# A change to a kernel

A Trainium2 kernel in Tile for eight cores. Each change is traced through the code before it is run; then its result is given, and at the end why.

## The inputs

From the reference program:

~~~python
D_MODEL = 1024
BATCH = 1
SEQ = 512
DEPTH = 2
GRID_W = 64
CTX_LEN = 256
EPS = 1e-6
F_MIN = 1e-6
A_HEAD_DIM = 128
A_HEADS = D_MODEL // (2 * A_HEAD_DIM)
A_WIDTH = A_HEADS * A_HEAD_DIM
HGRN_CHUNK = 64
B_GROUPS = 4
B_WIDTH = D_MODEL - A_WIDTH
B_GROUP_DIM = B_WIDTH // B_GROUPS
B_CHUNK = 128
EV_IN = 5 * A_WIDTH + 2 * B_WIDTH
C_WIDTH = D_MODEL // 4
C_GROUPS = 4
C_GROUP_DIM = C_WIDTH // C_GROUPS
MLA_V_DIM = 128
MLA_HEADS = (D_MODEL - C_WIDTH) // MLA_V_DIM
MLA_NOPE = 128
MLA_ROPE = 64
MLA_QK = MLA_NOPE + MLA_ROPE
Q_LORA = 384
KV_LORA = 256
OD_IN = C_WIDTH + Q_LORA + KV_LORA + MLA_ROPE
ROPE_THETA = 10000.0
ATTN_BLOCK = 128
D_FF = 2816
CONV_W = 3
kernel_name = 'hybrid_flow_backbone'
~~~

The reference program's inputs, by name, type and shape, before any split over the cores:

~~~text
x: bfloat16 [1, 512, 1024]
c: bfloat16 [1, 1024]
ctx: bfloat16 [1, 256, 1024]
c_ctx: bfloat16 [1024]
ada_w: bfloat16 [2, 1024, 6144]
ada_b: bfloat16 [2, 6144]
norm_mix_w: bfloat16 [2, 1024]
norm_ffn_w: bfloat16 [2, 1024]
ev_w_in: bfloat16 [1, 1024, 3584]
ev_lb_logits: bfloat16 [1, 2, 512]
ev_onorm_w: bfloat16 [1, 128]
ev_vnorm_w: bfloat16 [1, 4, 128]
ev_ws: bfloat16 [1, 4, 128, 128]
ev_bs: bfloat16 [1, 4, 128]
ev_w_out: bfloat16 [1, 1024, 1024]
od_w_in: bfloat16 [1, 1024, 960]
od_qa_norm_w: bfloat16 [1, 384]
od_w_qb: bfloat16 [1, 384, 1152]
od_kva_norm_w: bfloat16 [1, 256]
od_w_kvb: bfloat16 [1, 256, 1536]
od_q_norm_w: bfloat16 [1, 192]
od_k_norm_w: bfloat16 [1, 192]
od_w_out: bfloat16 [1, 1024, 1024]
ffn_w_up: bfloat16 [2, 1024, 5632]
ffn_conv_w: bfloat16 [2, 3, 2816]
ffn_conv_b: bfloat16 [2, 2816]
ffn_w_down: bfloat16 [2, 2816, 1024]
~~~

## The kernel

This version passes the check below. Parts that the changes do not touch are left out, as marked.

~~~python
import numpy as np
import ml_dtypes
from concourse import mybir, bass
import concourse.tile as tile
from concourse.kernels.custom_comms.mesh import tile_mesh_allgather_device, tile_mesh_alltoall_device
BF = mybir.dt.bfloat16
F32 = mybir.dt.float32
HF = mybir.dt.float16
U16 = mybir.dt.uint16
ALU = mybir.AluOpType
AF = mybir.ActivationFunctionType
AX = mybir.AxisListType
RG = [list(range(8))]
EPS = 1e-6
Z0 = float(np.log(1e-6 / (1.0 - 1e-6)))
# ... lines 16 to 24 left out
def _consts():
    eye = np.eye(128)
    core = np.stack([eye[::-1] if r & 1 else eye for r in range(8)])
    c64 = np.arange(64)
    ang = 2 * np.pi * np.outer(c64, c64) / 64
    cc = np.kron(np.eye(2), np.cos(ang)) / 8.0
    sc = -np.kron(np.eye(2), np.sin(ang)) / 8.0
    shared = np.stack([eye, cc, sc], axis=1)
    toks = np.concatenate([_own(r, 32) for r in range(8)])
    dft = np.zeros((8, 64, 8, 128))
    inv = 10000.0 ** (-np.arange(0, 32, 2, dtype=np.float32) / 32)
    rope = np.zeros((8, 64, 2, 64), np.float32)
    for r in range(8):
        own = _own(r, 32)
        a = 2 * np.pi * (np.outer(toks, own) % 512) / 512
        both = np.concatenate([np.cos(a), np.sin(a)], axis=1) / np.sqrt(512.0)
        dft[r] = both.reshape(8, 64, 128).transpose(1, 0, 2)
# ... lines 42 to 49 left out
    for h in LEVELS[1:]:
        masks.append((s // (2 * h) == u // (2 * h)) & (s % (2 * h) < h) & (u % (2 * h) >= h))
    masks.append((s // 8 == u // 8) & (s <= u))
    masks = np.stack(masks, axis=1).astype(np.uint16)
    return _bf(core), shared.reshape(128, 384).astype(np.float16), dft.reshape(8, 64, 1024).astype(np.float16), rope.reshape(8, 64, 128), masks
def kernel(tc, ins, outs, dbg=None):
    nc = tc.nc
    V, S, G, T, D = nc.vector, nc.scalar, nc.gpsimd, nc.tensor, nc.sync
    core_np, shared_np, dft_np, rope_np, mask_np = _consts()
    c_core = nc.inline_tensor(core_np, name="c_core")
    c_shared = nc.inline_tensor(shared_np, name="c_shared")
    c_dft = nc.inline_tensor(dft_np, name="c_dft")
    c_rope = nc.inline_tensor(rope_np, name="c_rope")
    c_mask = nc.inline_tensor(mask_np, name="c_mask")
    pid = nc.sync.snap(nc.sync.partition_id())
    dirv = nc.sync.snap(pid & 1)
    hd = nc.s_assert_within(nc.sync.snap(pid >> 1), 0, 3, skip_runtime_bounds_check_because="partition id is below 8")
    ds = bass.ds
    with tc.tile_pool(name="w", bufs=1) as W, tc.tile_pool(name="ps", bufs=7, space=bass.MemoryType.PSUM) as PS:
        evac_n = [0]
        early_cm = tc.tile_pool(name="early", bufs=1)
        E_ = early_cm.__enter__()
        pools = {"E": E_, "W": W}
        EARLY = set("xo adaA wz wq wv masks wsn wsA vnw scanm sT hT zc qT L kT c Vt uT gv Qt Kt Dc KtT wsT bsr vh msv rsv ysrc ms rsx abr rt rt2 Pmt vcl se Pb Sx".split())
# ... lines 74 to 80 stand in the diff
            if name in WTAG:
                return W.tile(shape, dt, name=name, tag=WTAG[name])
            if name in MTAG:
                return pools["M"].tile(shape, dt, name=name, tag=MTAG[name])
            return pools.get("M", W).tile(shape, dt, name=name)
        def ps(shape, dt=F32):
            return PS.tile(shape, dt, name="ps", tag="ps", padded_shape=None)
        pw_ = tc.tile_pool(name="pw", bufs=1, space=bass.MemoryType.PSUM)
        PW = pw_.__enter__()
        wps = PW.tile([128, 512], F32, name="wps")
        wrm = W.tile([128, 512], BF, name="wrm")
        nc.vector.memset(wrm[:], 0.5)
        def warm(n):
            for _ in range(n):
                T.matmul(wps[:], wrm[:, 0:128], wrm[:], start=True, stop=True)
        def psf(n, parts=128):
            t = PS.tile([128, 512], F32, name="ps", tag="ps")
            return t[0:parts, 0:n]
        SETS = {"E": "natural_log_exp_and_others", "S": "silu_and_others", "G": "gelu_apprx_tanh_and_others"}
        GROUP = {AF.Ln: "E", AF.Exp: "E", AF.Silu: "S", AF.Gelu_apprx_tanh: "G"}
# ... lines 101 to 110 left out
        def act(out, in_, func, **kw):
            table(GROUP[func])
            i = S.activation(out, in_, func, **kw)
            after(i, tbl["pre"])
            tbl["uses"].append(i)
            return i
        def rsq(out, in_):
            act(out, in_, AF.Ln, bias=epst[0:in_.shape[0], 0:1])
            act(out, out, AF.Exp, scale=-0.5)
        def copy(out, in_):
            evac_n[0] += 1
            if evac_n[0] % 2:
                V.tensor_copy(out, in_)
            else:
                S.copy(out, in_)
        def gated(dma, gate):
            if gate is not None:
                tc.add_manual_dep(dma.ins, gate.ins.name, mybir.DependencyInfo(mybir.DependencyClass.Sync, mybir.DependencyReason.DATA), reason="load after exchange")
            return dma
        def load(shape, dt, name, src, gate=None):
            t = sb(shape, dt, name)
            gated(D.dma_start(out=t[:], in_=src), gate)
# ... lines 133 to 137 left out
        def row_loads(dst, base, items, gate=None):
            n0 = 0
            for key, ap, n in items:
                if len(ap.shape) == 2:
                    ap = ap.flatten()
                gated(D.dma_start(out=dst[n0:n0 + n, :], in_=ap.rearrange("(r f) -> r f", f=128)), gate)
# ... lines 144 to 150 left out
        for i in range(6):
            if i < 2:
                src = ins["ctx"][0][ds((i + dira * (1 - 2 * i)) * 128, 128), :]
            else:
                j = i - 2
                src = ins["x"][0][ds((j + dira * (3 - 2 * j)) * 128, 128), :]
            t = sb([128, 1024], BF, f"xch{i}")
            xch.append((t, src))
        row_loads(rt, 0, (("c", ins["c"][0], 8), ("cc", ins["c_ctx"][:], 8)))
        shared = load([128, 3, 128], HF, "shared", c_shared[:, :].rearrange("p (a b) -> p a b", a=3))
        ident = shared[:, 0, :]
        adaA = load([128, 8, 256], BF, "adaA", ada0[:, :, ds(pid * 256, 256)])
        for t, src in xch:
            S.dma_start(out=t[:], in_=src)
        xch = [t for t, _ in xch]
        Pmt = load([128, 128], BF, "Pmt", c_core[ds(pid, 1), :, :].rearrange("o p b -> (o p) b"))
        Pm = Pmt[:]
        D.dma_start(out=rt[16:32, :], in_=ins["norm_mix_w"][:, :].flatten().rearrange("(r f) -> r f", f=128))
        D.dma_start(out=rt[32:48, :], in_=ins["norm_ffn_w"][:, :].flatten().rearrange("(r f) -> r f", f=128))
# ... lines 170 to 172 left out
        def load_ffn(l, gate=None, gate_dn=None):
            up = ins["ffn_w_up"][l].rearrange("(k p) c -> p k c", p=128)
            wup = sb([128, 8, 704], BF, f"wup{l}")
            gated(D.dma_start(out=wup[:, :, 0:FF], in_=up[:, :, ds(pid * FF, FF)]), gate)
            gated(D.dma_start(out=wup[:, :, FF:2 * FF], in_=up[:, :, ds(pid * FF + 2816, FF)]), gate)
            wdn = sb([128, 3, 1024], BF, f"wdn{l}")
            dn = ins["ffn_w_down"][l]
            for f, (o, m) in enumerate(FCH):
                gated(D.dma_start(out=wdn[0:m, f, :], in_=dn[ds(pid * FF + o, m), :]), gate_dn or gate)
            return wup, wdn
        ffw = [None, None]
        epst = sb([128, 1], F32, "epst")
        V.memset(epst[:], EPS)
# ... lines 186 to 192 left out
        pt = psf(16)
        T.matmul(pt, rt[0:16, :], ident[0:16, 0:16], start=True, stop=True)
        V.tensor_copy(vec[:, 0:16], pt)
        scT = sb([128, 16], HF, "scT")
        def silu_e(out, x_, t_, mul):
            act(t_, x_, AF.Exp, scale=-1.0)
            act(t_, t_, AF.Ln, bias=1.0)
            act(t_, t_, AF.Exp, scale=-1.0)
# ... lines 201 to 205 left out
        def vcol(key):
            o, n = rows[key]
            return vec[:, o:o + n]
        def ada_mm(src, nch, name):
            p = psf(nch * 2)
            for m in range(nch):
                for k in range(8):
                    T.matmul(p[:, 2 * m:2 * m + 2], src[:, k, m * 128:(m + 1) * 128], scT[:, k::8], start=(k == 0), stop=(k == 7))
# ... lines 214 to 218 left out
        tile_mesh_allgather_device(tc, mA[:].rearrange("p r a b -> p r (a b)"), mA_s[:].rearrange("p a b -> p (a b)"), "R p f -> S p R f", replica_groups=RG)
        scanm = sb([128, 6, 128], BF, "scanm")
        G.memset(scanm[:], 1.0)
        G.memset(scanm[:, :, 0:1], 0.0)
        QL = [sb([128, 6, 128], HF if i < 4 else F32, f"QL{i}") for i in range(5)]
        KL = [sb([128, 6, 128], HF if i < 4 else F32, f"KL{i}") for i in range(5)]
        for i in range(4):
            G.memset(QL[i][:], 0.0)
            G.memset(KL[i][:], 0.0)
        sT = sb([128, 6, 128], HF, "sT")
        G.memset(sT[:], 0.0)
# ... lines 230 to 232 left out
        for i in range(6):
            sqj = E_.tile([128, 1024], BF, name="sqj", tag="sqj", bufs=2)
            if i % 2 == 0:
                S.activation(sqj[:], xch[i][:], AF.Square, scale=1.0 / 32, accum_out=ms[:, i:i + 1])
            else:
                V.tensor_tensor_reduce(sqj[:], xch[i][:], xch[i][:], 1.0 / 1024, 0.0, ALU.mult, ALU.add, ms[:, i:i + 1])
            if i % 2:
                rsq(rsx[:, i - 1:i + 1], ms[:, i - 1:i + 1])
                for j in (i - 1, i):
                    p = sb([128, 128], HF, f"Pr{j}")
                    V.tensor_scalar(p[:], Pm, rsx[:, j:j + 1], None, ALU.mult)
                    Pr.append(p)
        pt = psf(48)
        T.matmul(pt, rt[:], ident[0:48, 0:48], start=True, stop=True)
        V.tensor_copy(vec[:, 16:48], pt[:, 16:48])
        pt = psf(96)
        T.matmul(pt, abr[:], ident[0:96, 0:96], start=True, stop=True)
        abT = sb([128, 96], F32, "abT")
        V.tensor_copy(abT[:], pt)
        nm, nf = vcol("nm"), vcol("nf")
        def bc2(ap, n):
            return ap.unsqueeze(2).to_broadcast([128, ap.shape[1], n])
        mAv = mA[:].rearrange("p r a b -> p (r a) b")
        mod0 = sb([128, 48, 2], F32, "mod0")
        gateA = V.tensor_tensor(mod0[:, 0:16, :], mAv, bc2(abT[:, 0:16], 2), ALU.add)
        wz = load([128, 8, 128], BF, "wz", win[:, :, ds((dirv + 2) * 512 + hd * 128, 128)], gateA)
        wq = load([128, 8, 128], BF, "wq", win[:, :, ds(hd * 128, 128)], gateA)
        wv = sb([128, 8, 384], BF, "wv")
        gated(D.dma_start(out=wv[:, :, 0:128], in_=win[:, :, ds(hd * 128 + 512, 128)]), gateA)
        xo = sb([96, 1024], BF, "xo")
        gated(D.dma_start(out=xo[0:32, :], in_=ins["x"][0][ds(pid * 32, 32), :]), gateA)
        gated(D.dma_start(out=xo[32:64, :], in_=ins["x"][0][ds(480 - pid * 32, 32), :]), gateA)
        gated(D.dma_start(out=xo[64:80, :], in_=ins["ctx"][0][ds(pid * 16, 16), :]), gateA)
        gated(D.dma_start(out=xo[80:96, :], in_=ins["ctx"][0][ds(240 - pid * 16, 16), :]), gateA)
        masks = load([128, 4, 128], U16, "masks", c_mask[:, :, :], gateA)
        for j, off in ((1, 2560), (2, 3072)):
            gated(D.dma_start(out=wv[:, :, j * 128:(j + 1) * 128], in_=win[:, :, ds(hd * 128 + off, 128)]), gateA)
        wsA = sb([128, 129], BF, "wsA")
        wsn = load([128, 128], BF, "wsn", ins["ev_ws"][0][ds(hd, 1), :, :].rearrange("o t s -> (o t) s"), gateA)
        gated(D.dma_start(out=wsA[:, 128:129], in_=ins["ev_bs"][0][ds(hd, 1), :].rearrange("o t -> t o")), gateA)
        vnw = load([128, 128], BF, "vnw", ins["ev_vnorm_w"][0][ds(hd, 1), :].to_broadcast([128, 128]), gateA)
        row_loads(rt2, 48, (("on", ins["ev_onorm_w"][0], 1), ("qa", ins["od_qa_norm_w"][0], 3),
# ... lines 275 to 278 left out
        gated(D.dma_start(out=adaB[:, :, 0:512], in_=ada0[:, :, ds(pid * 512 + 2048, 512)]), gateA)
        gated(D.dma_start(out=adaB[:, :, 512:1280], in_=ada1[:, :, ds(pid * 768, 768)]), gateA)
        wo0 = load([128, 8, 1024], BF, "wo0", ins["ev_w_out"][0].rearrange("(k p) c -> p k c", p=128), gateA)
        crow = sb([8, FF], BF, "crow")
        for l in range(2):
            gated(D.dma_start(out=crow[4 * l:4 * l + 3, :], in_=ins["ffn_conv_w"][l][:, ds(pid * FF, FF)]), gateA)
            gated(D.dma_start(out=crow[4 * l + 3:4 * l + 4, :], in_=ins["ffn_conv_b"][l:l + 1, ds(pid * FF, FF)]), gateA)
        def make_a(mod, j, nw, name):
            a = sb([128, 8, 2], F32, name)
            V.scalar_tensor_tensor(a[:], mod[:, 8 * j:8 * j + 8, :], 1.0, bc2(nw, 2), ALU.add, ALU.mult)
# ... lines 289 to 291 left out
        for (c0, c1, v) in ((0, 2, 1), (2, 6, 0)):
            for k in range(8):
# ... lines 294 to 298 left out
                if k % 2:
                    S.activation(o, p, AF.Identity, scale=a1_0[:, k, v:v + 1], bias=mod0[:, k, v:v + 1])
# ... lines 301 to 377 left out
        for tl, srcq, sc, eng in ((QL[4], qT, -1.0, V), (KL[4], kT, 1.0, G)):
            E = E_.tile([128, 768], F32, name="Ed", tag="df", bufs=3)
# ... lines 380 to 424 left out
        for i in range(5):
# ... lines 426 to 432 left out
            G.tensor_copy(s2[:], s[:])
            Sbf.append(s2)
        for li in (3, 2, 1, 0, 4):
            for hf in range(2):
# ... lines 437 to 441 left out
                if li == 0:
                    S.copy(sT[0:64, 3 * hf:3 * hf + 3, 64:128], pv3[0:64, :, 64:128])
                else:
                    V.copy_predicated(sT[:, 3 * hf:3 * hf + 3, :], masks[:, li - 1:li, :].to_broadcast([128, 3, 128]), pv3)
# ... lines 446 to 451 left out
        S.copy(wsA[:, 0:128], pw)
# ... lines 453 to 457 left out
        S.copy(wsT[:], pw[:, 0:128])
        S.copy(bsr[:], pw[0:1, 128:256])
# ... lines 460 to 462 left out
        for b in range(3):
            sqj = E_.tile([128, 1024], BF, name="sqj", tag="sqj", bufs=2)
            S.activation(sqj[:, 0:128], gv[:, b, :], AF.Square, scale=float(128 ** -0.5), accum_out=msv[:, b:b + 1])
        rsq(rsv[:], msv[:])
# ... lines 467 to 474 left out
        for n, (lo, nn, col, tw) in enumerate(((0, 1, 64, 16), (1, 1, 80, 16), (2, 2, 0, 32), (4, 2, 32, 32))):
# ... lines 476 to 482 left out
            dst = ysrc[:, ::-1, col:col + tw] if n % 2 else ysrc[:, :, col:col + tw]
            (V.tensor_copy if n % 2 else S.copy)(dst, p.rearrange("p (s t) -> p s t", t=tw))
        yr = sb([128, 8, 144], HF, "yr")
        tile_mesh_alltoall_device(tc, yr[:], ysrc[:], "R p S f -> S p R f", replica_groups=RG)
# ... lines 487 to 491 left out
        sgc = W.tile([128, 8, 64], F32, name="nt", tag="nt", bufs=2)[:].rearrange("p a b -> p (a b)")[:, 0:384]
        V.tensor_scalar(sgc, p, -40.0, None, ALU.max)
        silu_e(sg[:], sgc, sg[:], G)
        mB_s = ada_mm(adaB, 10, "mB_s")
        mB = sb([128, 8, 10, 2], F32, "mB")
        tile_mesh_allgather_device(tc, mB[:].rearrange("p r a b -> p r (a b)"), mB_s[:].rearrange("p a b -> p (a b)"), "R p f -> S p R f", replica_groups=RG)
        pt = psf(8)
        T.matmul(pt, rt2[:], ident[0:8, 0:8], start=True, stop=True)
        V.tensor_copy(vec[:, 48:56], pt)
        mod1 = sb([128, 48, 2], F32, "mod1")
        for v in range(2):
            V.tensor_tensor(mod0[:, 16:48, v].rearrange("p (r a) -> p r a", a=4), mB[:, :, 0:4, v], abT[:, 16:48].rearrange("p (r a) -> p r a", a=4), ALU.add)
            gate0 = V.tensor_tensor(mod1[:, :, v].rearrange("p (r a) -> p r a", a=6), mB[:, :, 4:10, v], abT[:, 48:96].rearrange("p (r a) -> p r a", a=6), ALU.add)
# ... lines 505 to 508 left out
        for f, (o, m) in enumerate(FCH):
            p = psf(8)
            T.matmul(p[0:m, :], crow[:, o:o + m], ident[0:8, 0:8], start=True, stop=True)
            t = sb([128, 8], F32, f"cw{f}")
            V.tensor_copy(t[0:m, :], p[0:m, :])
            cw.append(t)
        early_cm.__exit__(None, None, None)
        late_cm = tc.tile_pool(name="late", bufs=1, reuse_waits="tile")
        pools["M"] = late_cm.__enter__()
        def late(t, src, gate=None):
            gated(D.dma_start(out=t[:], in_=src), gate)
            return t
        oA = sb([128, 4, 96], F32, "oA")
        yb = sb([128, 4, 96], HF, "yb")
        yrv = yr[:].rearrange("p (h d) f -> p h d f", d=2)
        V.tensor_tensor(oA[:, :, 0:64], yrv[:, :, 0, 0:64], yrv[:, :, 1, 63::-1], ALU.add)
        V.tensor_tensor(oA[:, :, 64:96], yrv[:, :, 0, 64:96], yrv[:, :, 1, 95:63:-1], ALU.add)
        G.tensor_copy(yb[:, :, 0:32], yrv[:, :, 1, 127:95:-1])
        G.tensor_copy(yb[:, :, 32:64], yrv[:, :, 0, 96:128])
        G.tensor_copy(yb[:, :, 64:80], yrv[:, :, 1, 143:127:-1])
        G.tensor_copy(yb[:, :, 80:96], yrv[:, :, 0, 128:144])
        ffw[0] = load_ffn(0, gate0)
        sqA = sb([128, 384], BF, "sqA")
        oAf = oA[:].rearrange("p a b -> p (a b)")
        S.activation(sqA[:], oAf, AF.Square)
        G.tensor_tensor(sg[:], sg[:], oAf, ALU.mult)
        p = psf(384)
        T.matmul(p, ones128[:], sqA[:], start=True, stop=True)
        rsA = sb([128, 384], F32, "rsA")
        rsq(rsA[:], p)
        ya = sb([128, 4, 96], HF, "ya")
        V.scalar_tensor_tensor(ya[:].rearrange("p a b -> p (a b)"), rsA[:], vcol("on"), sg[:], ALU.mult, ALU.mult)
        if dbg:
            dbg("ya", ya[:]); dbg("yb", yb[:]); dbg("xl0", xl[:])
        def resid(x, p3, g):
            n = x.shape[2]
            nk = x.shape[1]
            t = W.tile([128, 8, 64], F32, name="nt", tag="nt", bufs=2)
            tv = t[:, 0:nk, 0:n]
            V.tensor_tensor(tv, p3, g.unsqueeze(2).to_broadcast([128, nk, n]), ALU.mult)
            V.tensor_tensor(x, x, tv, ALU.add)
        def resid_act(x, p3, g):
            nk, n = x.shape[1], x.shape[2]
            t = W.tile([128, 4, 32], F32, name="nt2", tag="nt2", bufs=2)
            for j in range(nk):
                S.activation(t[:, j, 0:n], p3[:, j, :], AF.Identity, scale=g[:, j:j + 1])
            V.tensor_tensor(x, x, t[:, 0:nk, 0:n], ALU.add)
# ... lines 556 to 567 left out
        def ffn_ag(h, n, name):
            hr = sb([128, 8, 8, n], HF, f"hr{name}")
            tile_mesh_allgather_device(tc, hr[:].rearrange("p r k t -> p r (k t)"), h[:].rearrange("p k t -> p (k t)"), "R p f -> S p R f", replica_groups=RG)
            return hr
        def ffn_up(l, hr, n, hid, first):
# ... lines 573 to 582 left out
            for f, (o, m) in enumerate(FCH):
                pg = up(o, m)
                w = cw[f]
                acc = pools["M"].tile([128, 512], F32, name="acc", tag="acc", bufs=3)
                a = acc[0:m, 0:TT]
                first.append(V.tensor_scalar(a, pg, w[0:m, 4 * l + 1:4 * l + 2], w[0:m, 4 * l + 3:4 * l + 4], ALU.mult, ALU.add))
                V.scalar_tensor_tensor(a[:, 1:TT], pg[:, 0:TT - 1], w[0:m, 4 * l:4 * l + 1], a[:, 1:TT], ALU.mult, ALU.add)
                V.scalar_tensor_tensor(a[:, 0:TT - 1], pg[:, 1:TT], w[0:m, 4 * l + 2:4 * l + 3], a[:, 0:TT - 1], ALU.mult, ALU.add)
                yield
                pv = up(FF + o, m)
                yield
                act(a, a, AF.Silu)
                hd_ = pools["M"].tile([128, 512], HF, name="hid", tag=f"hid{f}", bufs=2)
                V.tensor_tensor(hd_[0:m, 0:TT], a, pv, ALU.mult)
                hid.append(hd_)
                yield
        def run(g, n=1000):
            for _ in range(n):
                if next(g, StopIteration) is StopIteration:
                    return
        def ffn_down(l, hid, n, g, name, split, hf):
# ... lines 604 to 607 left out
            src = sb([128, 8, 8, w], HF, f"dsrc{name}{hf}")
            c0 = hf * TT // split
            for k0 in (0, 4):
# ... lines 611 to 616 left out
                for j in range(4):
                    kf, p = k0 + j, pp[j]
                    gk = g[:, kf:kf + 1]
                    if split == 1:
                        S.activation(src[:, :, kf, 0:H], p[:, 0:TT // 2].rearrange("p (s t) -> p s t", t=H), AF.Identity, scale=gk)
                        V.tensor_scalar(src[:, ::-1, kf, H:n], p[:, TT // 2:TT].rearrange("p (s t) -> p s t", t=H), gk, None, ALU.mult)
                    else:
                        p3 = p.rearrange("p (s t) -> p s t", t=H)
                        dst = src[:, ::-1, kf, :] if hf else src[:, :, kf, :]
                        if kf % 2:
                            S.activation(dst, p3, AF.Identity, scale=gk)
                        else:
                            V.tensor_scalar(dst, p3, gk, None, ALU.mult)
            rr = sb([128, 8, 8, w], HF, f"drr{name}{hf}")
            tile_mesh_alltoall_device(tc, rr[:].rearrange("p r k t -> p r (k t)"), src[:].rearrange("p r k t -> p r (k t)"), "R p S f -> S p R f", replica_groups=RG)
            return rr
        def ffn_reduce_half(rr, x, w, hf):
            p = psf(8 * w)
            for r in range(8):
                T.matmul(p, ident, rr[:, r, :, :].rearrange("p k t -> p (k t)"), start=(r == 0), stop=(r == 7))
            xh = x[:, :, hf * w:(hf + 1) * w]
            return V.tensor_tensor(xh, xh, p.rearrange("p (k t) -> p k t", t=w), ALU.add)
        h2c = sb([128, 8, 32], HF, "h2c")
        h2l = sb([128, 8, 64], HF, "h2l")
        norm_mod(xc, 32, a2_0[:, :, 1], mod0[:, 24:32, 1], h2c, 8)
        hrc = ffn_ag(h2c, 32, "c0")
        norm_mod(xl, 64, a2_0[:, :, 0], mod0[:, 24:32, 0], h2l, 8)
        hrl = ffn_ag(h2l, 64, "l0")
        hidc, hidl, gates = [], [], []
        upc, upl = ffn_up(0, hrc, 32, hidc, gates), ffn_up(0, hrl, 64, hidl, [])
        ms_pe = tc.manual_schedule(engines={mybir.EngineType.PE})
        ms_pe.__enter__()
        run(upc)
        gate2 = gates[0]
        ldd = lambda shape, dt, nm_, src, g: late(sb(shape, dt, nm_), src, g)
# ... lines 652 to 658 stand in the diff
        run(upl, 3)
        rrc = ffn_down(0, hidc, 32, mod0[:, 40:48, 1], "c0", 1, 0)
        kva = vcol("kva")
        swp = lambda ap: ap.rearrange("p (x y f) -> p x y f", x=2, y=2)[:, :, ::-1, :]
        nsw = lambda ap: ap.rearrange("p (x y f) -> p x y f", x=2, y=2)
        wt = {}
        for nm_, w_ in (("q", qpw), ("k", kpw)):
            cw_ = sb([64, 64], F32, f"cw_{nm_}")
            sw_ = sb([64, 64], F32, f"sw_{nm_}")
            G.tensor_tensor(cw_[:], rope[:, 0, :], w_[:], ALU.mult)
            G.tensor_tensor(nsw(sw_[:]), nsw(rope[:, 1, :]), swp(w_[:]), ALU.mult)
            wt[nm_] = (cw_, sw_)
        cwq = sb([64, 6, 64], F32, "cwq")
        swq = sb([64, 6, 64], F32, "swq")
        G.tensor_copy(cwq[:], wt["q"][0][:].unsqueeze(1).to_broadcast([64, 6, 64]))
        G.tensor_copy(swq[:], wt["q"][1][:].unsqueeze(1).to_broadcast([64, 6, 64]))
        qkw = sb([128, 1], F32, "qkw")
# ... lines 676 to 707 stand in the diff
            T.matmul(pt[0:64, 2 * n:3 * n], kvl[0:n, 256:320], ident[0:n, 0:n], start=True, stop=True)
# ... lines 709 to 815 stand in the diff
        rrl.append(ffn_down(0, hidl, 64, mod0[:, 40:48, 0], "l0", 2, 1))
        run(cc, 1)
        ffn_reduce_half(rrl[0], xl, 32, 0)
        run(cc, 1)
# ... lines 820 to 881 stand in the diff
            pc = psf(256)
            for o, kn_, kp_ in ((pc, k2c, kvc), (pl, k2l, kvl_)):
                for a in range(2):
                    hh = 2 * pr + a
                    T.matmul(o[64 * a:64 * a + 64, :], QN[:, hh, :], kn_[:, :, hh, :], start=True, stop=False)
                    T.matmul(o[64 * a:64 * a + 64, :], QP[:, hh, :], kp_[0:64, :, 2, :], start=False, stop=True)
            scs.append((pl, pc))
        def smax(pr):
            pl, pc = scs[pr]
            mx = sb([128, 4], F32, f"mx{pr}")
            V.tensor_reduce(mx[:, 0:1], pc, AX.X, ALU.max, negate=True)
            V.tensor_reduce(mx[:, 1:2], pl, AX.X, ALU.max, negate=True)
            V.tensor_tensor(mx[:, 2:3], mx[:, 0:1], mx[:, 1:2], ALU.min)
            sm = sb([128, 4], F32, f"sm{pr}")
            pe = pools["M"].tile([128, 768], HF, name="pe", tag="pe", bufs=2)
            act(pe[:, 0:256], pc, AF.Exp, bias=mx[:, 2:3], accum_out=sm[:, 0:1])
            act(pe[:, 256:768], pl, AF.Exp, bias=mx[:, 2:3], accum_out=sm[:, 1:2])
            sfx.append((pe, sm))
        def sdiv(pr):
            pe, sm = sfx[pr]
            V.tensor_tensor(sm[:, 2:3], sm[:, 0:1], sm[:, 1:2], ALU.add)
            V.reciprocal(sm[:, 3:4], sm[:, 2:3])
            dgi = pools["M"].tile([128, 128], HF, name="dgi", tag="dgi", bufs=2)
            V.tensor_scalar(dgi[:], ident, sm[:, 3:4], None, ALU.mult)
            pT = pools["M"].tile([128, 6, 128], HF, name="pT", tag="pT", bufs=2)
            for q in range(2):
# ... lines 908 to 911 left out
                (V.tensor_copy if q else S.copy)(pT[:, 3 * q:3 * q + 3, :], p.rearrange("p (a b) -> p a b", b=128))
            return pT
        def pvo(pr, pT):
            po = psf(256)
            for j in range(2):
                for i in range(6):
                    T.matmul(po[:, j * 128:(j + 1) * 128], KV[:, i, j * 128:(j + 1) * 128], pT[:, i, :], start=(i == 0), stop=(i == 5))
            ol = pools["M"].tile([128, 2, 128], HF, name="ol", tag="ol", bufs=2)
            V.tensor_copy(ol[:], po.rearrange("p (a b) -> p a b", b=128))
            po = psf(128)
            for a in range(2):
                hh = 2 * pr + a
                for j in range(2):
                    T.matmul(po[:, 64 * a:64 * a + 64], wv1[:, j, hh, 128:256], ol[:, j, 64 * a:64 * a + 64], start=(j == 0), stop=(j == 1))
            S.copy(yT[:, 2 + 2 * pr:4 + 2 * pr, :], po.rearrange("p (a b) -> p a b", b=64))
        def wout(k0, k1):
            p = psf(512)
            for kf in range(8):
                for kc in range(k0, k1):
                    T.matmul(p[:, kf * 64:(kf + 1) * 64], wo1[:, kc, kf * 128:(kf + 1) * 128], yT[:, kc, :], start=(kc == k0), stop=(kc == k1 - 1))
# ... lines 932 to 938 stand in the diff
            smax(1)
            scores(2)
            pT0 = sdiv(0)
            smax(2)
            pvo(0, pT0)
            pT1 = sdiv(1)
            pvo(1, pT1)
            pT2 = sdiv(2)
            wout(0, 6)
            pvo(2, pT2)
# ... lines 949 to 954 stand in the diff
        h3 = sb([128, 8, 64], HF, "h3")
        norm_mod(xl, 64, a2_1[:, :, 0], mod1[:, 24:32, 0], h3, 8)
        table("S")
        hid1 = []
        run(ffn_up(1, ffn_ag(h3, 64, "l1"), 64, hid1, []))
        rr1 = [ffn_down(1, hid1, 64, mod1[:, 40:48, 0], "l1", 2, hf) for hf in range(2)]
        def emit(hf, xh):
            xb = sb([128, 8, 32], HF, f"xb{hf}")
            V.tensor_copy(xb[:], xh)
            xot = sb([32, 1024], BF, f"xot{hf}")
            for q in range(2):
                p = psf(512, 32)
                for j in range(4):
                    T.matmul(p[:, j * 128:(j + 1) * 128], xb[:, 4 * q + j, :], ident, start=True, stop=True)
                (S.copy if q else V.tensor_copy)(xot[:, q * 512:(q + 1) * 512], p)
            xall = sb([32, 8, 1024], BF, f"xall{hf}")
            tile_mesh_allgather_device(tc, xall[:], xot[:], "R p f -> S p R f", replica_groups=RG)
            src = xall[:, ::-1, :] if hf else xall[:]
            D.dma_start(out=outs[0][0][256 * hf:256 * hf + 256, :].rearrange("(r p) f -> p r f", p=32), in_=src)
# ... lines 974 to 976 left out
        late_cm.__exit__(None, None, None)
        pw_.__exit__(None, None, None)
~~~

## The check

Each version is built for the chip and then run in the instruction-level simulator with its race detector on. The run must end, and the outputs must be finite and agree with the reference within bounds. A version can fail by a data race, a semaphore race, a deadlock, NaN or inf, wrong values, a read of memory that it has not written, or a refusal by the build. The simulator fills memory that was never written with NaN and refuses most reads of bytes that still belong to an earlier tile. Tile gives a tile its slot at its first write; tiles of one tag take their slots in the order in which the code first writes them, while other ready work may be reordered; a deadlock over slots is found when the kernel is built.

## Change 1, to the kernel above

~~~diff
--- before.py
+++ after.py
@@ -74,7 +74,7 @@
         EARLY |= {f"xch{i}" for i in range(6)} | {f"QL{i}" for i in range(5)} | {f"KL{i}" for i in range(5)} | {f"Sf{i}" for i in range(5)} | {f"Sb{i}" for i in range(5)} | {f"Pr{i}" for i in range(6)}
         WTAG = {"wo0": "wo", "wo1": "wo", "adaB": "big", "xall0": "big", "xall1": "wo", "wi1": "big", "wup0": "wup", "wup1": "wup", "wdn0": "wdn", "wdn1": "wdn"}
         MTAG = {"hrl0": "hrl", "kr2l": "hrl", "hrl1": "hrl", "dsrcl00": "dsl0", "dsrcl10": "dsl0", "dsrcl01": "dsl1", "dsrcl11": "dsl1", "drrl00": "drl0", "drrl10": "drl0", "drrl01": "drl1", "drrl11": "drl1",
-                "hrc0": "hrc", "dsrcc00": "dsc", "drrc00": "drc", "kr2c": "hrc", "fr": "dsc", "qsq": "qsq", "ksl": "qsq", "ksc": "qsq"}
+                "hrc0": "hrc", "dsrcc00": "dsc", "drrc00": "drc", "krc": "hrc", "qsq": "qsq", "rsA": "rsA", "rt1q": "rsA", "oA": "oA", "rt2q": "oA", "ksl": "qsq", "ksc": "qsq"}
         def sb(shape, dt, name):
             if name in EARLY:
                 return E_.tile(shape, dt, name=name)
@@ -652,7 +652,9 @@
         rope = ldd([64, 2, 64], F32, "rope", c_rope[ds(pid, 1), :, :].rearrange("o p (a b) -> p (o a) b", a=2), gate2)
         qpw = ldd([64, 64], BF, "qpw", ins["od_q_norm_w"][0:1, 128:192].to_broadcast([64, 64]), gate2)
         kpw = ldd([64, 64], BF, "kpw", ins["od_k_norm_w"][0:1, 128:192].to_broadcast([64, 64]), gate2)
-        dft = ldd([64, 8, 128], HF, "dft", c_dft[ds(pid, 1), :, :].rearrange("o p (a b) -> p (o a) b", a=8), gate2)
+        dft = sb([128, 8, 128], HF, "dft")
+        for a in range(2):
+            gated(D.dma_start(out=dft[64 * a:64 * a + 64, :, :], in_=c_dft[ds(pid, 1), :, :].rearrange("o p (a b) -> p (o a) b", a=8)), gate2)
         wi1 = ldd([128, 8, 960], BF, "wi1", ins["od_w_in"][0].rearrange("(k p) c -> p k c", p=128), gate2)
         wkvb = ldd([128, 2, 1536], BF, "wkvb", ins["od_w_kvb"][0].rearrange("(k p) c -> p k c", p=128), gate2)
         wqb = ldd([128, 3, 1152], BF, "wqb", ins["od_w_qb"][0].rearrange("(k p) c -> p k c", p=128), gate2)
@@ -676,32 +678,23 @@
         sc_ = float(192 ** -0.5)
         G.tensor_scalar(qkw[:], vcol("qn"), sc_, None, ALU.mult)
         G.tensor_tensor(qkw[:], qkw[:], vcol("kn"), ALU.mult)
-        packc = sb([128, 3, 32], HF, "packc")
-        packl = sb([128, 3, 64], HF, "packl")
+        packc = sb([128, 9, 32], HF, "packc")
+        packl = sb([128, 320], HF, "packl")
+        pkl = packl[:, 0:192].rearrange("p (a b) -> p a b", b=64)
         G.memset(packc[64:128, 2, :], 0.0)
-        G.memset(packl[64:128, 2, :], 0.0)
-        def kv_chain(n, h, pack, lat, name, res):
-            p2 = psf(320, n)
-            for k in range(8):
-                T.matmul(p2, h[:, k, :], wi1[:, k, 640:960], start=(k == 0), stop=(k == 7))
+        G.memset(pkl[64:128, 2, :], 0.0)
+        def gather(t, src, shape, name):
+            r = sb(shape, HF, name)
+            tile_mesh_allgather_device(tc, r[:], src, "R p f -> S p R f", replica_groups=RG)
+            return r
+        def lat_stats(p2, n, name):
             ms_ = sb([64, 2], F32, f"kms{name}")
-            rs_ = sb([64, 2], F32, f"krs{name}")
             jk = pools["M"].tile([64, 512], BF, name="jk", tag="jk", bufs=2)
             S.activation(jk[0:n, 0:256], p2[:, 0:256], AF.Square, scale=1.0 / 16, accum_out=ms_[0:n, 0:1])
             S.activation(jk[0:n, 256:320], p2[:, 256:320], AF.Square, scale=1.0 / 8, accum_out=ms_[0:n, 1:2])
-            kpe = sb([64, 64], F32, f"kpe{name}")
-            if lat:
-                t2 = sb([64, 64], F32, "kpt")
-                V.tensor_tensor(kpe[:], p2[:, 256:320], wt["k"][0][:], ALU.mult)
-                V.tensor_tensor(nsw(t2[:]), swp(p2[:, 256:320]), nsw(wt["k"][1][:]), ALU.mult)
-                V.tensor_tensor(kpe[:], kpe[:], t2[:], ALU.add)
-            else:
-                V.tensor_tensor(kpe[0:n, :], p2[:, 256:320], kpw[0:n, :], ALU.mult)
-            rsq(rs_[0:n, :], ms_[0:n, :])
-            kvl = sb([64, 320], HF, f"kvl{name}")
-            V.tensor_scalar(kvl[0:n, 0:256], p2[:, 0:256], rs_[0:n, 0:1], None, ALU.mult)
-            S.activation(kvl[0:n, 256:320], kpe[0:n, :], AF.Identity, scale=rs_[0:n, 1:2])
-            yield
+            rsq(ms_[0:n, :], ms_[0:n, :])
+            return ms_
+        def lat_T(kvl, n, pack):
             pt = psf(3 * n)
             for j in range(2):
                 T.matmul(pt[:, j * n:(j + 1) * n], kvl[0:n, j * 128:(j + 1) * 128], ident[0:n, 0:n], start=True, stop=True)
@@ -709,107 +702,64 @@
             V.tensor_scalar(pack[:, 0, :], pt[:, 0:n], kva[:, 0:1], None, ALU.mult)
             S.activation(pack[:, 1, :], pt[:, n:2 * n], AF.Identity, scale=kva[:, 1:2])
             V.tensor_copy(pack[0:64, 2, :], pt[0:64, 2 * n:3 * n])
-            r = sb([128, 8, 3, n], HF, f"kvr{name}")
-            tile_mesh_allgather_device(tc, r[:].rearrange("p r k t -> p r (k t)"), pack[:].rearrange("p k t -> p (k t)"), "R p f -> S p R f", replica_groups=RG)
-            res.append(r)
-            yield
+        def k_mm(pack, n):
             kk = []
             for q in range(2):
                 pk = psf(384, n)
                 for j in range(2):
                     T.matmul(pk, pack[:, j, :], wkvb[:, j, :].rearrange("p (h c) -> p h c", c=256)[:, 3 * q:3 * q + 3, 0:128], start=(j == 0), stop=(j == 1))
                 kk.append(pk)
-            ks = sb([64, 6, 128], F32, f"ks{name}")
-            kr = sb([64, 6], F32, f"kr{name}")
-            kb = sb([64, 6, 128], HF, f"kb{name}")
-            for q in range(2):
-                S.activation(ks[0:n, 3 * q:3 * q + 3, :], kk[q].rearrange("p (h c) -> p h c", c=128), AF.Square, scale=float(128 ** -0.5))
-                V.tensor_reduce(kr[0:n, 3 * q:3 * q + 3], ks[0:n, 3 * q:3 * q + 3, :], AX.X, ALU.add)
+            return kk
+        def k_sq(kk, q, ks, kr, n):
+            S.activation(ks[0:n, 3 * q:3 * q + 3, :], kk[q].rearrange("p (h c) -> p h c", c=128), AF.Square, scale=float(128 ** -0.5))
+            V.tensor_reduce(kr[0:n, 3 * q:3 * q + 3], ks[0:n, 3 * q:3 * q + 3, :], AX.X, ALU.add)
+        def k_norm(kk, kr, kb, n):
             rsq(kr[0:n, :], kr[0:n, :])
             V.tensor_tensor(kb[0:n, 0:3, :], kk[0].rearrange("p (h c) -> p h c", c=128), kr[0:n, 0:3].unsqueeze(2).to_broadcast([n, 3, 128]), ALU.mult)
             for hh in range(3, 6):
                 S.activation(kb[0:n, hh, :], kk[1][:, (hh - 3) * 128:(hh - 2) * 128], AF.Identity, scale=kr[0:n, hh:hh + 1])
-            yield
+        def k_T(kb, n, dst):
             pt = psf(6 * n)
             for hh in range(6):
                 T.matmul(pt[:, hh * n:(hh + 1) * n], kb[0:n, hh, :], ident[0:n, 0:n], start=True, stop=True)
-            pack2 = sb([128, 6, n], HF, f"pck2{name}")
-            V.tensor_copy(pack2[:], pt.rearrange("p (h t) -> p h t", t=n))
-            r2 = sb([128, 8, 6, n], HF, f"kr2{name}")
-            tile_mesh_allgather_device(tc, r2[:].rearrange("p r k t -> p r (k t)"), pack2[:].rearrange("p k t -> p (k t)"), "R p f -> S p R f", replica_groups=RG)
-            res.append(r2)
+            V.tensor_copy(dst, pt.rearrange("p (h t) -> p h t", t=n))
+        def k_tiles(name):
+            return sb([64, 6, 128], F32, f"ks{name}"), sb([64, 6], F32, f"kr{name}"), sb([64, 6, 128], HF, f"kb{name}")
+        def ctx_chain(h, res):
+            n = 32
+            p2 = psf(320, n)
+            for k in range(8):
+                T.matmul(p2, h[:, k, :], wi1[:, k, 640:960], start=(k == 0), stop=(k == 7))
+            kpe = sb([64, 64], F32, "kpec")
+            V.tensor_tensor(kpe[0:n, :], p2[:, 256:320], kpw[0:n, :], ALU.mult)
+            rs_ = lat_stats(p2, n, "c")
+            kvl = sb([64, 320], HF, "kvlc")
+            V.tensor_scalar(kvl[0:n, 0:256], p2[:, 0:256], rs_[0:n, 0:1], None, ALU.mult)
+            S.activation(kvl[0:n, 256:320], kpe[0:n, :], AF.Identity, scale=rs_[0:n, 1:2])
+            yield
+            lat_T(kvl, n, packc)
+            yield
+            kk = k_mm(packc, n)
+            ks, kr, kb = k_tiles("c")
+            for q in range(2):
+                k_sq(kk, q, ks, kr, n)
+            k_norm(kk, kr, kb, n)
+            yield
+            k_T(kb, n, packc[:, 3:9, :])
+            r = gather(None, packc[:].rearrange("p k t -> p (k t)"), [128, 8, 288], "krc")
+            res.append(r)
             yield
         QN = sb([128, 6, 64], HF, "QN")
         QP = sb([64, 6, 64], HF, "QP")
-        def q_chain(h):
-            pq = psf(384, 64)
-            for k in range(8):
-                T.matmul(pq, h[:, k, :], wi1[:, k, 256:640], start=(k == 0), stop=(k == 7))
-            qms = sb([64, 1], F32, "qms")
-            jk = pools["M"].tile([64, 512], BF, name="jk", tag="jk", bufs=2)
-            S.activation(jk[:, 0:384], pq, AF.Square, scale=float(384 ** -0.5), accum_out=qms[:])
-            rsq(qms[:], qms[:])
-            ql = sb([64, 384], HF, "ql")
-            V.tensor_scalar(ql[:], pq, qms[:, 0:1], None, ALU.mult)
-            yield
-            pt = psf(192)
-            for j in range(3):
-                T.matmul(pt[:, j * 64:(j + 1) * 64], ql[:, j * 128:(j + 1) * 128], ident[0:64, 0:64], start=True, stop=True)
-            qlT = sb([128, 3, 64], HF, "qlT")
-            V.tensor_tensor(qlT[:], pt.rearrange("p (j t) -> p j t", t=64), vcol("qa").unsqueeze(2).to_broadcast([128, 3, 64]), ALU.mult)
-            yield
-            qsq = sb([64, 6, 192], F32, "qsq")
-            qr = sb([64, 2, 6], F32, "qr")
-            xr = sb([64, 6, 64], F32, "xr")
-            pks = []
-            for q in range(3):
-                pk = psf(384, 64)
-                for j in range(3):
-                    T.matmul(pk, qlT[:, j, :], wqb[:, j, q * 384:(q + 1) * 384], start=(j == 0), stop=(j == 2))
-                pk3 = pk.rearrange("p (h c) -> p h c", c=192)
-                hs = slice(2 * q, 2 * q + 2)
-                S.activation(qsq[:, hs, :], pk3, AF.Square)
-                S.copy(xr[:, hs, :], pk3[:, :, 128:192])
-                V.tensor_reduce(qr[:, 0, hs], qsq[:, hs, 0:128], AX.X, ALU.add)
-                V.tensor_reduce(qr[:, 1, hs], qsq[:, hs, 128:192], AX.X, ALU.add)
-                pks.append(pk3)
-            for j, sc in ((0, 1.0 / 128), (1, 1.0 / 64)):
-                act(qr[:, j, :], qr[:, j, :], AF.Ln, bias=epst[0:64, 0:1], scale=sc)
-            act(qr[:], qr[:], AF.Exp, scale=-0.5)
-            t1 = sb([64, 6, 64], F32, "rt1q")
-            t2 = sb([64, 6, 64], F32, "rt2q")
-            V.tensor_tensor(t1[:], xr[:], cwq[:], ALU.mult)
-            xs = xr[:].rearrange("p h c -> p (h c)").rearrange("p (z y f) -> p z y f", y=2, f=16)
-            v4 = lambda t: t[:].rearrange("p h c -> p (h c)").rearrange("p (z y f) -> p z y f", y=2, f=16)
-            V.tensor_tensor(v4(t2), xs[:, :, ::-1, :], v4(swq), ALU.mult)
-            V.tensor_tensor(t1[:], t1[:], t2[:], ALU.add)
-            qn_ = sb([64, 6, 128], HF, "qn_")
-            qpb = sb([64, 6, 64], HF, "qpb")
-            for hh in range(6):
-                src = pks[hh // 2][:, hh % 2, 0:128]
-                if hh < 3:
-                    S.activation(qn_[:, hh, :], src, AF.Identity, scale=qr[:, 0, hh:hh + 1])
-                else:
-                    V.tensor_scalar(qn_[:, hh, :], src, qr[:, 0, hh:hh + 1], None, ALU.mult)
-            V.tensor_tensor(qpb[:], t1[:], qr[:, 1, :].unsqueeze(2).to_broadcast([64, 6, 64]), ALU.mult)
-            yield
-            pt = psf(384)
-            for hh in range(6):
-                T.matmul(pt[:, hh * 64:(hh + 1) * 64], qn_[:, hh, :], ident[0:64, 0:64], start=True, stop=True)
-            V.tensor_scalar(QN[:].rearrange("p a b -> p (a b)"), pt, qkw[:, 0:1], None, ALU.mult)
-            pt = psf(384, 64)
-            for hh in range(6):
-                T.matmul(pt[:, hh * 64:(hh + 1) * 64], qpb[:, hh, :], ident[0:64, 0:64], start=True, stop=True)
-            S.activation(QP[:].rearrange("p a b -> p (a b)"), pt, AF.Identity, scale=sc_)
-            yield
+        QPK = sb([128, 6, 64], HF, "QPK")
         run(upl, 2)
         gate3 = ffn_reduce_half(rrc, xc, 32, 0)
         wo1 = ldd([128, 8, 1024], BF, "wo1", ins["od_w_out"][0].rearrange("(k p) c -> p k c", p=128), gate3)
         hc1 = sb([128, 8, 32], HF, "hc1")
         norm_mod(xc, 32, a1_1[:, :, 1], mod1[:, 0:8, 1], hc1, 8)
         run(upl)
-        resc, resl = [], []
-        cc = kv_chain(32, hc1, packc, False, "c", resc)
+        resc = []
+        cc = ctx_chain(hc1, resc)
         run(cc, 1)
         rrl = [ffn_down(0, hidl, 64, mod0[:, 40:48, 0], "l0", 2, 0)]
         run(cc, 1)
@@ -820,62 +770,138 @@
         warm(3)
         gate4 = ffn_reduce_half(rrl[1], xl, 32, 1)
         ffw[1] = load_ffn(1, gate3, gate4)
-        warm(6)
+        warm(5)
         if dbg:
             dbg("xl2", xl[:])
             dbg("xc2", xc[:])
+        ms_va = tc.manual_schedule(engines={mybir.EngineType.DVE, mybir.EngineType.Activation})
+        ms_va.__enter__()
         hl1 = sb([128, 8, 64], HF, "hl1")
         norm_mod(xl, 64, a1_1[:, :, 0], mod1[:, 0:8, 0], hl1, 8)
-        warm(4)
-        cl = kv_chain(64, hl1, packl, True, "l", resl)
-        cq = q_chain(hl1)
+        krc = resc[0][:].rearrange("p r (k t) -> p r k t", t=32)
         LT = sb([128, 2, 768], HF, "LT")
         KV = sb([128, 6, 256], HF, "KV")
-        def kv_tok(i2):
+        def kv_tok(i2, cp):
             p = psf(512)
             for a in range(2):
                 for j in range(2):
                     i = 2 * i2 + a
                     T.matmul(p[:, a * 256 + j * 128:a * 256 + j * 128 + 128], LT[:, j, 128 * i:128 * i + 128], ident, start=True, stop=True)
-            (V.tensor_copy if i2 == 1 else S.copy)(KV[:, 2 * i2:2 * i2 + 2, :], p.rearrange("p (a b) -> p a b", b=256))
-        S.copy(LT[:, :, 0:256].rearrange("p j (r t) -> p j r t", t=32), resc[0][:, :, 0:2, :].rearrange("p r j t -> p j r t"))
-        kv_tok(0)
-        run(cl, 1)
-        run(cq, 1)
-        warm(1)
-        run(cl, 1)
-        run(cq, 1)
-        warm(1)
-        run(cl, 1)
-        run(cq, 1)
-        pf = psf(256, 64)
+            cp(KV[:, 2 * i2:2 * i2 + 2, :], p.rearrange("p (a b) -> p a b", b=256))
+        p2 = psf(320, 64)
         for k in range(8):
-            T.matmul(pf, hl1[:, k, :], wi1[:, k, 0:256], start=(k == 0), stop=(k == 7))
-        fx = sb([64, 256], HF, "fx")
-        V.tensor_copy(fx[:], pf)
-        fr = sb([64, 8, 256], HF, "fr")
-        tile_mesh_allgather_device(tc, fr[:], fx[:], "R p f -> S p R f", replica_groups=RG)
-        run(cl)
-        V.tensor_copy(LT[:, :, 256:768].rearrange("p j (r t) -> p j r t", t=64), resl[0][:, :, 0:2, :].rearrange("p r j t -> p j r t"))
-        kv_tok(1)
-        kv_tok(2)
-        kvc, k2c = resc
-        kvl_, k2l = resl
-        wv1 = wkvb[:].rearrange("p j (h c) -> p j h c", c=256)
+            T.matmul(p2, hl1[:, k, :], wi1[:, k, 640:960], start=(k == 0), stop=(k == 7))
+        rs_ = lat_stats(p2, 64, "l")
+        kpe = sb([64, 64], F32, "kpel")
+        t2 = sb([64, 64], F32, "kpt")
+        V.tensor_tensor(kpe[:], p2[:, 256:320], wt["k"][0][:], ALU.mult)
+        V.tensor_tensor(nsw(t2[:]), swp(p2[:, 256:320]), nsw(wt["k"][1][:]), ALU.mult)
+        V.tensor_tensor(kpe[:], kpe[:], t2[:], ALU.add)
+        kvl = sb([64, 320], HF, "kvll")
+        V.tensor_scalar(kvl[:, 0:256], p2[:, 0:256], rs_[:, 0:1], None, ALU.mult)
+        V.tensor_scalar(kvl[:, 256:320], kpe[:], rs_[:, 1:2], None, ALU.mult)
+        pq = psf(384, 64)
+        for k in range(8):
+            T.matmul(pq, hl1[:, k, :], wi1[:, k, 256:640], start=(k == 0), stop=(k == 7))
+        qms = sb([64, 1], F32, "qms")
+        jk = pools["M"].tile([64, 512], BF, name="jk", tag="jk", bufs=2)
+        S.activation(jk[:, 0:384], pq, AF.Square, scale=float(384 ** -0.5), accum_out=qms[:])
+        rsq(qms[:], qms[:])
+        lat_T(kvl, 64, pkl)
+        ql = sb([64, 384], HF, "ql")
+        V.tensor_scalar(ql[:], pq, qms[:, 0:1], None, ALU.mult)
+        pf = psf(128)
+        for a in range(2):
+            for k in range(8):
+                T.matmul(pf[64 * a:64 * a + 64, :], hl1[:, k, :], wi1[:, k, 128 * a:128 * a + 128], start=(k == 0), stop=(k == 7))
+        S.copy(packl[:, 192:320], pf)
+        krl = gather(None, packl[:], [128, 8, 320], "kvrl")
+        kk = k_mm(pkl, 64)
+        ks, kr, kb = k_tiles("l")
+        pt = psf(192)
+        for j in range(3):
+            T.matmul(pt[:, j * 64:(j + 1) * 64], ql[:, j * 128:(j + 1) * 128], ident[0:64, 0:64], start=True, stop=True)
+        qlT = sb([128, 3, 64], HF, "qlT")
+        k_sq(kk, 0, ks, kr, 64)
+        k_sq(kk, 1, ks, kr, 64)
+        V.tensor_tensor(qlT[:], pt.rearrange("p (j t) -> p j t", t=64), vcol("qa").unsqueeze(2).to_broadcast([128, 3, 64]), ALU.mult)
+        qsq = sb([64, 6, 192], F32, "qsq")
+        qr = sb([64, 2, 6], F32, "qr")
+        xr = sb([64, 6, 64], F32, "xr")
+        t1 = sb([64, 6, 64], F32, "rt1q")
+        t2 = sb([64, 6, 64], F32, "rt2q")
+        pks = []
+        def q_mm(q):
+            pk = psf(384, 64)
+            for j in range(3):
+                T.matmul(pk, qlT[:, j, :], wqb[:, j, q * 384:(q + 1) * 384], start=(j == 0), stop=(j == 2))
+            pks.append(pk.rearrange("p (h c) -> p h c", c=192))
+        def q_sq(q):
+            hs = slice(2 * q, 2 * q + 2)
+            S.copy(xr[:, hs, :], pks[q][:, :, 128:192])
+            S.activation(qsq[:, hs, :], pks[q], AF.Square)
+        def q_red(q):
+            hs = slice(2 * q, 2 * q + 2)
+            V.tensor_reduce(qr[:, 0, hs], qsq[:, hs, 0:128], AX.X, ALU.add)
+            V.tensor_reduce(qr[:, 1, hs], qsq[:, hs, 128:192], AX.X, ALU.add)
+        q_mm(0)
+        k_norm(kk, kr, kb, 64)
+        q_mm(1)
+        q_sq(0)
+        k_T(kb, 64, QPK[:])
+        k2l = gather(None, QPK[:].rearrange("p k t -> p (k t)"), [128, 8, 384], "kr2l")
+        q_mm(2)
+        q_red(0)
+        q_sq(1)
+        q_red(1)
+        q_sq(2)
+        S.copy(LT[:, :, 0:256].rearrange("p j (r t) -> p j r t", t=32), krc[:, :, 0:2, :].rearrange("p r j t -> p j r t"))
+        q_red(2)
+        kv_tok(0, S.copy)
+        for j, sc in ((0, 1.0 / 128), (1, 1.0 / 64)):
+            act(qr[:, j, :], qr[:, j, :], AF.Ln, bias=epst[0:64, 0:1], scale=sc)
+        act(qr[:], qr[:], AF.Exp, scale=-0.5)
+        v4 = lambda t: t[:].rearrange("p h c -> p (h c)").rearrange("p (z y f) -> p z y f", y=2, f=16)
+        V.tensor_tensor(t1[:], xr[:], cwq[:], ALU.mult)
+        V.tensor_tensor(v4(t2), v4(xr)[:, :, ::-1, :], v4(swq), ALU.mult)
+        V.tensor_tensor(t1[:], t1[:], t2[:], ALU.add)
+        qn_ = sb([64, 6, 128], HF, "qn_")
+        qpb = sb([64, 6, 64], HF, "qpb")
+        V.tensor_tensor(qpb[:], t1[:], qr[:, 1, :].unsqueeze(2).to_broadcast([64, 6, 64]), ALU.mult)
+        for hh in range(6):
+            src = pks[hh // 2][:, hh % 2, 0:128]
+            if hh < 4:
+                S.activation(qn_[:, hh, :], src, AF.Identity, scale=qr[:, 0, hh:hh + 1])
+            else:
+                V.tensor_scalar(qn_[:, hh, :], src, qr[:, 0, hh:hh + 1], None, ALU.mult)
+        V.tensor_copy(LT[:, :, 256:768].rearrange("p j (r t) -> p j r t", t=64), krl[:, :, 0:128].rearrange("p r (j t) -> p j r t", t=64))
+        warm(2)
+        pt = psf(384, 64)
+        for hh in range(6):
+            T.matmul(pt[:, hh * 64:(hh + 1) * 64], qpb[:, hh, :], ident[0:64, 0:64], start=True, stop=True)
+        S.activation(QP[:].rearrange("p a b -> p (a b)"), pt, AF.Identity, scale=sc_)
+        pt = psf(384)
+        for hh in range(6):
+            T.matmul(pt[:, hh * 64:(hh + 1) * 64], qn_[:, hh, :], ident[0:64, 0:64], start=True, stop=True)
+        V.tensor_scalar(QN[:].rearrange("p a b -> p (a b)"), pt, qkw[:, 0:1], None, ALU.mult)
+        kv_tok(1, V.tensor_copy)
+        kv_tok(2, S.copy)
         yT = sb([128, 8, 64], HF, "yT")
         AB = sb([128, 2, 128], HF, "AB")
         pab = psf(256)
         for cb in range(2):
             for r in range(8):
-                T.matmul(pab[:, cb * 128:(cb + 1) * 128], fr[:, r, cb * 128:(cb + 1) * 128], dft[:, r, :], start=(r == 0), stop=(r == 7))
+                T.matmul(pab[:, cb * 128:(cb + 1) * 128], krl[64 * cb:64 * cb + 64, r, 192:320], dft[64 * cb:64 * cb + 64, r, :], start=(r == 0), stop=(r == 7))
         S.copy(AB[:].rearrange("p a b -> p (a b)"), pab)
-        run(cq)
         pab = psf(128)
         for cb in range(2):
             T.matmul(pab[:, cb * 64:(cb + 1) * 64], shared[:, 1, :], AB[:, cb, 0:64], start=True, stop=False)
             T.matmul(pab[:, cb * 64:(cb + 1) * 64], shared[:, 2, :], AB[:, cb, 64:128], start=False, stop=True)
         S.copy(yT[:, 0:2, :], pab.rearrange("p (a b) -> p a b", b=64))
-        warm(2)
+        wv1 = wkvb[:].rearrange("p j (h c) -> p j h c", c=256)
+        kvl_ = krl[:, :, 0:192].rearrange("p r (k t) -> p r k t", t=64)
+        k2l = k2l[:].rearrange("p r (k t) -> p r k t", t=64)
+        kvc, k2c = krc, krc[:, :, 3:9, :]
         scs, sfx = [], []
         def scores(pr):
             pl = psf(512)
@@ -932,7 +958,7 @@
             t = W.tile([128, 8, 64], F32, name="nt", tag="nt", bufs=2)
             V.tensor_tensor(t[:], p.rearrange("p (a b) -> p a b", b=64), mod1[:, 16:24, 0].unsqueeze(2).to_broadcast([128, 8, 64]), ALU.mult)
             V.tensor_tensor(xl[:], xl[:], t[:], ALU.add)
-        with tc.manual_schedule(engines={mybir.EngineType.DVE, mybir.EngineType.Activation}):
+        if True:
             scores(0)
             smax(0)
             scores(1)
@@ -949,6 +975,7 @@
             if dbg:
                 dbg("yT", yT[:])
             wout(6, 8)
+        ms_va.__exit__(None, None, None)
         ms_pe.__exit__(None, None, None)
         if dbg:
             dbg("xl3", xl[:])
~~~

### Trace

1. The hunks in order.
 - MTAG: drops `kr2c` and `fr`; adds `krc` on tag `hrc`, `rsA`/`rt1q` on `rsA`, `oA`/`rt2q` on `oA`.
 - `dft` becomes [128,8,128], filled by two DMAs into partitions 0-63 and 64-127.
 - `packc` is [128,9,32]; `packl` is [128,320] with view `pkl`; helpers replace `kv_chain`.
 - `ctx_chain` sends one gather, `krc` [128,8,288].
 - The latent path is written out flat: `kvrl` [128,8,320], `QPK`, `kr2l` [128,8,384]. `fr` is removed; its data travels in `packl[:, 192:320]`.
 - `pab` reads `krl` and `dft` at partitions 64*cb.
 - DVE and Activation are put in manual order from before `norm_mod(xl...)` to after `wout(6, 8)`.

2. Tags. Does `krc` collide? `k_tiles("c")` makes `sb([64, 6], F32, f"kr{name}")`, which is also named `krc`, so this small tile takes tag `hrc` too. Order on the tag: `hrc0`, then `kr` at the first `k_sq`, then the gather result. `hrc0` is last read in `run(upc)`. `kr` is last read in `k_norm`, one yield before `k_T` and the gather. Each holder is done in code order before the next first write, so no slot cycle arises. The slot is max(4096, 24, 4608) bytes.
 Tag `qsq`: `ksc`, `ksl`, `qsq`. `ksl` is last read by `k_sq(kk, 1, ...)`, which precedes `q_sq(0)`. `rsA` ends with `ya`, and `oA` with the multiply into `sg`; both come before `rt1q` and `rt2q`. These are orderly.

3. Space. `kvrc` (1536 bytes), the old `kvrl` (3072) and the two `pck2` tiles (384 + 768) go. The new `kvrl` (5120), `QPK` (768), the `hrc` growth (512) and the packs (384 + 256) come. The two shared F32 tiles save 3072. The net is negative.

4. Is `resc[0]` ready? `ctx_chain` yields after `kvl`, after `lat_T`, after `k_norm`, and after the gather with `res.append(r)`. The code has four `run(cc, 1)` calls before `krc = resc[0][:]`: two around `ffn_down(..., 0)` and two around `ffn_reduce_half(rrl[0], ...)`. The fourth reaches the append.

5. Are all gathered bytes written? `packc`: planes 0 and 1 by `lat_T`, plane 2 by the copy on 0-63 and `G.memset` on 64-127, planes 3-8 by `k_T(kb, n, packc[:, 3:9, :])`, a [128,6,32] destination from 192 PSUM columns. `packl`: columns 0-191 the same way through `pkl`, 192-319 by `S.copy(packl[:, 192:320], pf)`, before the gather. `QPK` is fully written by `k_T`. No unwritten byte is sent.

6. `pf`. `T.matmul(pf[64 * a:64 * a + 64, :], hl1[:, k, :], wi1[:, k, 128 * a:128 * a + 128], ...)`: K=128, M=64. For a=0 the output is quadrants 0-1, for a=1 quadrants 2-3. The second `start=True` clears bits only over its own quadrants, as the Trainium skill's PSUM page measures the zero region. These are column tiles on disjoint partitions, which may share a bank.

7. PSUM slots: 7 under tag `ps`. Is there a cycle now that PE, DVE and ACT are all in code order? `p2` is freed by `kvl`, `pq` by `ql`, `lat_T`'s `pt` by its three copies. After `k_mm`, `kk` holds 2 and the `qlT` `pt` 1; `q_mm(0)` makes 4. `k_norm` ends `kk`; then pks0, pks1, `k_T`'s `pt`, pks2 are 4, and `kv_tok(0)` adds one. The `qn_` loop ends the pks before `scores`. Every reader stands earlier in code than the allocation that needs its slot, so at most about 5 are live and no cycle forms.

8. Values. q rows: hh 0-3 on ACT, 4-5 on DVE, each with `qr[:, 0, hh:hh + 1]`; all six are covered. `xr`, `t1`, `t2` keep the old formulas. `LT` columns 256-767 come from `krl[:, :, 0:128]`, split j by t with t=64: right. `kvl_` plane 2 is columns 128-191; `k2c` is planes 3-8. The scores index `kn_[:, :, hh, :]` and `kp_[0:64, :, 2, :]` fits both. `kv_tok(1, ...)` and `kv_tok(2, ...)` follow the `LT` copy.

9. DFT operands. `fr[:, r, cb*128:...]` (token on partitions 0-63) becomes `krl[64*cb + t, r, 192 + c]`, which holds wi1 column 128*cb + c: right. `dft` holds the same table in both halves, so the contraction is right in value.

10. DFT placement in the array. `T.matmul(pab[:, cb * 128:(cb + 1) * 128], krl[64 * cb:64 * cb + 64, r, 192:320], dft[64 * cb:64 * cb + 64, r, :], ...)`. Trips:
 - cb=0, r=0: K=64 from partition 0, row tile 0, output 128 partitions, bytes 0-511 of the bank.
 - cb=0, r=7: row tile 0, same bytes.
 - cb=1, r=0: operands start at partition 64, so row tile 64; output again all 128 partitions, bytes 512-1023 of the same bank.
 - cb=1, r=7: row tile 64.
 `pab = psf(256)` is one PSUM tile, one bank. Both row tiles therefore write one bank in all four quadrants.

11. Does anything hold the cb=1 matmul until the last cb=0 one has landed? Both are TensorE instructions in one queue, so they get queue order only. The Trainium skill's PSUM page states that different row tiles may not access one bank at the same time, that the ISA does not restrict it, and that such writes in one tiling mode raised the collision error at 4 or more fp32 columns; here there are 128. The skill's TensorE page gives matmuls on different row groups a start offset of about 4 ns, so (cb=0, r=7) and (cb=1, r=0) overlap in flight. Disjoint columns do not help: the conflict is per bank and quadrant. No other instruction stands between the two; `ms_pe` fixes the order, and in that order the two are neighbours. Before the change `fr` and `dft` both started at partition 0, so all 16 matmuls shared one row tile.

12. Other places for the same fault. In `scores`, the K=64 `QP` matmul starts at partition 0, never 64. The transposes of `kvl`, `ql`, `kb`, `qn_` and `qpb` all start at partition 0. Only `pab` meets rows 64-127 alone.

13. Remaining: the contents of `norm_mod`, `table` and `after` inside the manual order are left out and carry no weight here. `ms_va` exits before `ms_pe`, properly nested.

14. Weighing: tags, slots, bytes and values close. The one open place is `pab`: two row tiles write one bank with no wait between them, on every schedule because PE order is fixed. The forecast is an unordered PSUM bank conflict at the first cb=1 matmul. The residual doubt is whether the detector models row tiles.

Verdict before the run: it fails with a data race (chance of passing: 27 in 100).

### Result

The version failed with a data race.

~~~text
concourse.bass_interp.WorkerRaceCondition: Worker process crashed during simulation: 1 (exit code 1), 2 (exit code 1), 3 (exit code 1), 4 (exit code 1), 5 (exit code 1), 6 (exit code 1), 7 (exit code 1), 8 (exit code 1)
Worker 1 raised bass_rust.PsumBankConflict: PSUM bank conflict (core 0): PE WRITE(ps_1905) and the earlier PE WRITE(ps_1905) both use PSUM bank 3, partitions 0-31, and nothing orders them: the earlier instruction is PE instruction #1780 and engine PE is only synchronized with PE instructions through #1720. PSUM collision: two Tensor Engine matmuls from different row tiles (stationary operands at SBUF partitions 0 and 64, tiling mode 64x128) write the same PSUM bank quadrant (partitions 0-127 and 0-127) without ordering. The PE array runs different row tiles of one tiling mode concurrently; on  [cut]
Prior Instruction I-1913 :  PE Matmult out=[dt.float32@ps_1905_set:[[512, 128], [1, 128]]] in=[dt.float16@dft_1251_set+896:[[1024, 64], [1, 128]], dt.float16@kvrl_1774_set+2432:[[2560, 64], [1, 128]]] start_tensor_calc=False stop_tensor_calc=True tile_size=(64, 128) tile_position=(0, 0) ldweights=False  layer=timed_kernel
Current Instruction I-1914 :  PE Matmult wait:S[DMAHW1_88]>=112 out=[dt.float32@ps_1905_set+128:[[512, 128], [1, 128]]] in=[dt.float16@dft_1251_set+65536:[[1024, 64], [1, 128]], dt.float16@kvrl_1774_set+164032:[[2560, 64], [1, 128]]] start_tensor_calc=True stop_tensor_calc=False tile_size=(64, 128) tile_position=(64, 0) ldweights=False  layer=timed_kernel
Prior Instruction Traceback:
File "kernel.py", line 894, in kernel
T.matmul(pab[:, cb * 128:(cb + 1) * 128], krl[64 * cb:64 * cb + 64, r, 192:320], dft[64 * cb:64 * cb + 64, r, :], start=(r == 0), stop=(r == 7))
~~~

## Trying a fix

Steps 10 and 11 found this: #1780, I-1913, is the cb=0, r=7 matmul at row tile 0; I-1914, the cb=1, r=0 matmul at row tile 64, also writes ps_1905 in bank 3. Each row tile needs its own PSUM tile.

~~~diff
--- before.py
+++ after.py
@@ -889,9 +889,9 @@
         yT = sb([128, 8, 64], HF, "yT")
         AB = sb([128, 2, 128], HF, "AB")
-        pab = psf(256)
         for cb in range(2):
+            pab = psf(128)
             for r in range(8):
-                T.matmul(pab[:, cb * 128:(cb + 1) * 128], krl[64 * cb:64 * cb + 64, r, 192:320], dft[64 * cb:64 * cb + 64, r, :], start=(r == 0), stop=(r == 7))
-        S.copy(AB[:].rearrange("p a b -> p (a b)"), pab)
+                T.matmul(pab, krl[64 * cb:64 * cb + 64, r, 192:320], dft[64 * cb:64 * cb + 64, r, :], start=(r == 0), stop=(r == 7))
+            S.copy(AB[:, cb, :], pab)
         pab = psf(128)
         for cb in range(2):
~~~

The eight matmuls of each row tile now fill a PSUM tile of their own, and two live tiles never share a bank. One more of the 7 slots is taken, but every earlier tile has its reader earlier in the fixed engine order, so no slot cycle should form. AB receives the same columns. The risk is a second fault in the attention lines that the first run never reached. Chance of passing: 88 in 100.

The patched version passed the check.

The run confirms that separate tiles for the two row tiles remove the conflict, and that the feared slot cycle and second fault did not show under this check; the patched version was not run on a chip. The patch cures the fault and keeps the merged gather and the split contraction. It gives up one further PSUM slot and the single copy into `AB`. The try's "Each row tile needs its own PSUM tile" is stricter than the rule: a shared tile would also do if the first cb=1 matmul waited for the completion of the last cb=0 one. The printed lines show no other place to mend.

## Why change 1 failed

The rule that decides the case is in the message and on the Trainium skill's PSUM page: matmuls from different row tiles of one tiling mode must not write one bank and quadrant unordered, and software has to order them. Queue order is not enough. Before the change all the operands of these matmuls started at partition 0, so one row tile did all the writes. A chip can be harmed: the skill's measurement gives error 1004 at 4 or more fp32 columns, and here there are 128.

The trace in hindsight. The forecast was right, and steps 10 and 11 decided it.

Step 14, "with no wait between them": I-1914 does carry `S[DMAHW1_88]>=112`, but that wait is on a DMA semaphore, likely for the second `dft` load, and does not order it after I-1913.

Step 7, "`q_mm(0)` makes 4": `q_mm(0)` reads `qlT`, whose write is the last read of that `pt`, so at its first write two `kk` tiles and one `pk` are needed, 3. The conclusion stands.

The doubt whether the detector models row tiles is settled: it does. The patched version passed, so no second fault was hidden behind this one in the check.

To carry over. When a change moves matmul operands to another start partition with K of 64 or less, check that matmuls from different row tiles of one tiling mode do not write the same PSUM bank and quadrant with only queue order between them, even in disjoint columns; give each row tile its own PSUM tile, or make the later matmul wait for the earlier one to complete.
